# A change to a kernel

A Trainium2 kernel in Tile for eight cores. Each change is traced through the code before it is run; then its result is given, and at the end why.

## The inputs

From the reference program:

~~~python
D_MODEL = 1024
BATCH = 1
SEQ = 256
DEPTH = 2
CHUNK = 64
HEAD_DIM = 64
SSM_WIDTH = D_MODEL // 4
ATT_WIDTH = (D_MODEL - SSM_WIDTH) // 2
RET_WIDTH = D_MODEL - SSM_WIDTH - ATT_WIDTH
ATT_HEADS = ATT_WIDTH // HEAD_DIM
RET_HEADS = RET_WIDTH // HEAD_DIM
IN_COLS = 3 * ATT_WIDTH + 4 * RET_WIDTH + SSM_WIDTH
ATT_LEFT_CHUNKS = 8
ATT_BAND = (ATT_LEFT_CHUNKS + 1) * CHUNK
REL_CLIP = 256
ROPE_BASE = 10000.0
SSM_GROUP = 16
SSM_GROUPS = SSM_WIDTH // SSM_GROUP
SSM_STATE = 64
PEER_HEADS = 8
PEER_TOPK = 16
PEER_NKEYS = 128
PEER_QDIM = 256
PEER_N = PEER_NKEYS * PEER_NKEYS
PEER_BLOCK = 128
EPS = 1e-6
kernel_name = 'hybrid_streaming_encoder_block'
~~~

The reference program's inputs, by name, type and shape, before any split over the cores:

~~~text
x: bfloat16 [1, 256, 1024]
c: bfloat16 [1, 1024]
w_ada: bfloat16 [2, 1024, 6144]
b_ada: bfloat16 [2, 6144]
norm_mix: bfloat16 [2, 1024]
norm_ffn: bfloat16 [2, 1024]
w_in: bfloat16 [2, 1024, 2944]
rel_bias: bfloat16 [2, 6, 513]
ssm_lambda_re: bfloat16 [2, 16, 64]
ssm_lambda_im: bfloat16 [2, 16, 64]
ssm_log_dt: bfloat16 [2, 16]
ssm_b_re: bfloat16 [2, 16, 64, 16]
ssm_b_im: bfloat16 [2, 16, 64, 16]
ssm_c_re: bfloat16 [2, 16, 16, 64]
ssm_c_im: bfloat16 [2, 16, 16, 64]
ssm_d: bfloat16 [2, 256]
w_glu: bfloat16 [2, 256, 512]
merge_gain: bfloat16 [2, 1024]
w_out: bfloat16 [2, 1024, 1024]
peer_w_q: bfloat16 [2, 1024, 2048]
peer_subkeys: bfloat16 [2, 8, 2, 128, 128]
peer_u: bfloat16 [2, 16384, 1024]
peer_v: bfloat16 [2, 16384, 1024]
final_norm: bfloat16 [1024]
~~~

## The kernel

This version passes the check below. Parts that the changes do not touch are left out, as marked.

~~~python
import math
import numpy as np
import concourse.bass as bass
from concourse import mybir
BF = mybir.dt.bfloat16
F32 = mybir.dt.float32
U32 = mybir.dt.uint32
AL = mybir.AluOpType
AF = mybir.ActivationFunctionType
AX = mybir.AxisListType
GROUP = [list(range(8))]
EPS = 1e-6
HEAD_SLOTS = (0, 2, 3, 4, 6, 7)
CAND = ((0, 0, 1, 16), (16, 1, 3, 8), (40, 4, 4, 3), (52, 8, 8, 1))
MAGIC = float(1.5 * 2 ** 23)
TWO_PI = 6.283185
def input_shard_spec():
    e = ("core_a", "core_b", "hbm")
    return {
        "x": (None, e, None),
        "ssm_lambda_re": (None, e, None),
        "ssm_lambda_im": (None, e, None),
# ... lines 23 to 48 left out
    sel = np.zeros((48, 3, 240), np.float32)
# ... lines 50 to 53 left out
def kernel(tc, ins, outs, dbg=None):
    nc = tc.nc
    V, S, P, T, SP = nc.vector, nc.scalar, nc.gpsimd, nc.tensor, nc.sync
# ... lines 57 to 61 left out
    pid = SP.partition_id()
    hsel = (pid * 3) // 4
    cp = tc.sbuf_pool(name="const", bufs=1)
    wk = tc.sbuf_pool(name="work", bufs=1)
    pp = tc.psum_pool(name="ps", bufs=6)
    pu = tc.psum_pool(name="pu", bufs=2)
    E = mybir.EngineType
    with cp as cp, wk as wk, pp as pp, pu as pu, tc.manual_schedule(engines={E.PE, E.DVE, E.Activation, E.SP}):
        def ps_tile(shape, dt=F32, name="ps"):
            n = int(np.prod(shape[1:]))
            t = pp.tile([128, 2048 // mybir.dt.size(dt)], dt, name=name, tag="ps")
            a = t[0:shape[0], 0:n]
            if len(shape) == 3:
                a = a.rearrange("p (a b) -> p a b", a=shape[1])
            elif len(shape) == 4:
                a = a.rearrange("p (a b c) -> p a b c", a=shape[1], b=shape[2])
            return a
        def exchange(dst, src, mode, pat):
            with tc.collective(replica_groups=GROUP, shared_outs=[dst], sems=1) as cc:
                (r,) = cc.sems
                inc = cc.remote_dma_broadcast_einops(dst, src, remote_sem=r, **{mode: pat})
                cc.wait_inc(r, inc, acquire=[dst])
        idf = cp.tile([128, 128], F32, name="idf")
        idb = cp.tile([128, 128], BF, name="idb")
        P.memset(idf[:], 0.0)
        P.affine_select(out=idf[:], in_=idf[:], compare_op=AL.not_equal, fill=1.0, base=0,
                        pattern=[[-1, 128]], channel_multiplier=1)
        rowc = wk.tile([8, 128], BF, name="rowc", tag="snd")
        S.dma_start(out=rowc[:], in_=ins["c"][0].rearrange("(k p) -> k p", p=128))
        xs = cp.tile([128, 256], F32, name="xs0")
        xb = cp.tile([128, 256], BF, name="xb")
        for q in range(4):
            (S if q % 2 else SP).dma_start(out=xb[32 * q:32 * q + 32, :], in_=ins["x"][0][:, q * 256:(q + 1) * 256])
        rows = wk.tile([44, 128], BF, name="rows", tag="snd2")
        lamr = cp.tile([2, 3, 128], BF, name="lamr")
        ldt2 = cp.tile([2, 2], BF, name="ldt2")
        drow = cp.tile([2, 32], BF, name="drow")
        P.dma_start(out=lamr[:, 0, :], in_=ins["ssm_lambda_re"].rearrange("l g p -> l (g p)"))
        P.dma_start(out=lamr[:, 1, :], in_=ins["ssm_lambda_im"].rearrange("l g p -> l (g p)"))
        P.dma_start(out=ldt2[:], in_=ins["ssm_log_dt"][:, :])
        P.dma_start(out=drow[:], in_=ins["ssm_d"][:, :])
        braw = cp.tile([128, 2, 2, 16], BF, name="braw")
        cn = cp.tile([32, 2, 2, 128], BF, name="cn")
        P.memset(cn[:], 0.0)
        for ri, nm in enumerate(("ssm_b_re", "ssm_b_im")):
            P.dma_start(out=braw[:, :, ri, :], in_=ins[nm].rearrange("l g p c -> (g p) l c"))
        for ri, nm in enumerate(("ssm_c_re", "ssm_c_im")):
            for g in range(2):
                P.dma_start(out=cn[16 * g:16 * g + 16, :, ri, 64 * g:64 * g + 64], in_=ins[nm][:, g].rearrange("l c p -> c l p"))
        def wada_src(l):
            return ins["w_ada"][l].rearrange("(k p) c -> p k c", p=128)
        def load_wada_a(l):
            wa = wk.tile([128, 8, 768], BF, name=f"wa{l}", tag="wa")
            for k in range(0, 8, 4):
                SP.dma_start(out=wa[:, k:k + 4, 0:256], in_=wada_src(l)[:, k:k + 4, 0:2048][:, :, bass.ds(pid * 256, 256)])
            return wa
        def load_wada_b(l, wa, gate=None):
            if gate is not None:
                V.tensor_copy(wa[0:1, 0, 256:257], gate)
            for k in range(0, 8, 2):
                SP.dma_start(out=wa[:, k:k + 2, 256:768], in_=wada_src(l)[:, k:k + 2, 2048:6144][:, :, bass.ds(pid * 512, 512)])
        def load_win(l, gate=None):
            wt = cp.tile([128, 8, 608], BF, name=f"wt{l}", tag="wt", bufs=1)
            if gate is not None:
                V.tensor_copy(wt[0:1, 0, 448:449], gate)
            w = ins["w_in"][l].rearrange("(k p) c -> p k c", p=128)
            def sec(dst, base):
                SP.dma_start(out=wt[:, :, dst:dst + 64], in_=w[:, :, base:base + 384][:, :, bass.ds(hsel * 64, 64)])
            SP.dma_start(out=wt[:, :, 448:480], in_=w[:, :, 2688:2944][:, :, bass.ds(pid * 32, 32)])
            for dst, base in ((128, 1152), (192, 1536), (0, 0), (64, 384), (256, 768), (320, 1920), (384, 2304)):
                sec(dst, base)
            return wt
        def swap_win(wt):
            sv = wt[:, :, 128:256].rearrange("p k (s h j) -> p k s h j", s=2, h=2)
            dv = wt[:, :, 480:608].rearrange("p k (s h j) -> p k s h j", s=2, h=2)
            for h in range(2):
                S.copy(dv[:, :, :, h, :], sv[:, :, :, 1 - h, :])
        rels = {}
        def load_rel(l):
            rr = wk.tile([128, 256], BF, name=f"rr{l}", tag="rr", bufs=1)
            b = ins["rel_bias"][l][bass.ds(hsel, 1), 129:385]
            src = bass.AP(b.tensor, b.offset, [[1, 128], [1, 256]], runtime_checks=b.runtime_checks)
            SP.dma_start(out=rr[:], in_=src)
            rels[l] = rr
        relb = []
        def make_rel(l):
            bt = cp.tile([128, 384], F32, name=f"bt{l}")
            f = rels[l][:]
            st = f.ap[0][0]
            def rev(off, n):
                return bass.AP(f.tensor, f.offset + off, [[st, 128], [-1, n]])
            S.copy(bt[:, 0:128], rev(127, 128))
            S.copy(bt[:, 128:384], rev(255, 256))
            P.memset(bt[0:64, 64:128], -1e30)
            P.memset(bt[0:64, 320:384], -1e30)
            relb.append(bt)
        wa0 = load_wada_a(0)
        for l in range(2):
            SP.dma_start(out=rows[6 * l:6 * l + 2, :],
                         in_=ins["b_ada"][l, 0:2048][bass.ds(pid * 256, 256)].rearrange("(k p) -> k p", p=128))
            SP.dma_start(out=rows[6 * l + 2:6 * l + 6, :],
                         in_=ins["b_ada"][l, 2048:6144][bass.ds(pid * 512, 512)].rearrange("(k p) -> k p", p=128))
        SP.dma_start(out=rows[12:28, :], in_=ins["norm_mix"].rearrange("l (k p) -> (l k) p", p=128))
        SP.dma_start(out=rows[28:44, :], in_=ins["norm_ffn"].rearrange("l (k p) -> (l k) p", p=128))
        wts = [load_win(0)]
        rot = cp.tile([128, 2, 256], F32, name="rot")
        dec = cp.tile([128, 384], F32, name="dec")
        def load_tabs(gate):
            V.tensor_copy(rot[0:1, 0, 0:1], gate)
            SP.dma_start(out=rot[:], in_=rot_d[:, :, :])
            load_rel(0)
            SP.dma_start(out=dec[:], in_=dec_d[:, :, :].rearrange("h p c -> p h c")[:, bass.ds(hsel, 1), :])
            load_small()
            SP.dma_start(out=selr[:], in_=sel_d[:, :, :])
        rowm = cp.tile([16, 128], BF, name="rowm")
        sel = cp.tile([48, 3, 240], BF, name="sel")
        fnb = cp.tile([128, 256], BF, name="fnb")
        def load_small():
            for l in range(2):
                o = 8 * l
                SP.dma_start(out=rowm[o:o + 6, 0:64], in_=ins["merge_gain"][l][0:384].rearrange("(k p) -> k p", p=64))
                SP.dma_start(out=rowm[o:o + 6, 64:128], in_=ins["merge_gain"][l][384:768].rearrange("(k p) -> k p", p=64))
                SP.dma_start(out=rowm[o + 6:o + 8, :], in_=ins["merge_gain"][l][768:1024].rearrange("(k p) -> k p", p=128))
        selr = wk.tile([48, 3, 240], F32, name="selr", tag="z1")
        def load_late():
            for q in range(4):
                SP.dma_start(out=fnb[32 * q:32 * q + 32, :],
                             in_=ins["final_norm"][q * 256:(q + 1) * 256].unsqueeze(0).broadcast_to([32, 256]))
        nhalf = cp.tile([128, 8], F32, name="nhalf")
        P.memset(nhalf[:], -0.5)
        onesb = cp.tile([128, 1], BF, name="onesb")
        P.memset(onesb[:], 1.0)
        trow = cp.tile([128, 256], F32, name="trow")
        P.iota(trow[:], [[1, 256]], base=0, channel_multiplier=0, allow_small_or_imprecise_dtypes=True)
        V.tensor_copy(idb[:], idf[:])
        sblk = cp.tile([128, 128], F32, name="sblk")
        V.tensor_reduce(out=sblk[:, 0:32], in_=idf[:].rearrange("p (q t) -> p t q", q=4), axis=AX.X, op=AL.add)
        V.tensor_scalar(out=sblk[:, 0:32], in0=sblk[:, 0:32], scalar1=1.0 / 1024, scalar2=None, op0=AL.mult)
        for q in range(1, 4):
            V.tensor_copy(sblk[:, 32 * q:32 * q + 32], sblk[:, 0:32])
        def load_wout(l, gate=None):
            wo = cp.tile([128, 8, 1024], BF, name=f"wo{l}", tag="wo", bufs=1)
            w = ins["w_out"][l]
            wr = w[0:768, :].rearrange("(s n p) c -> s p n c", p=64, s=2)
            wg = wk.tile([32, 8, 512], BF, name=f"wg{l}", tag="wg")
            if gate is not None:
                V.tensor_copy(wg[0:1, 0, 0:1], gate)
            SP.dma_start(out=wg[:], in_=ins["w_glu"][l].rearrange("(r p) c -> p r c", p=32))
            for n in range(2):
                SP.dma_start(out=wo[:, 6 + n, :], in_=w[768 + 128 * n:896 + 128 * n, :])
            for s in range(2):
                for n in range(0, 6, 2):
                    SP.dma_start(out=wo[64 * s:64 * s + 64, n:n + 2, :], in_=wr[s, :, n:n + 2, :])
            return wo, wg
        def scale_wout(l, wo):
            for k in range(6, 8):
                V.tensor_scalar(out=wo[:, k, :], in0=wo[:, k, :], scalar1=colm[:, 8 * l + k:8 * l + k + 1],
                                scalar2=None, op0=AL.mult)
        def load_wq(l):
            wq = cp.tile([128, 8, 256], BF, name=f"wq{l}", tag="wqh", bufs=1)
            src = ins["peer_w_q"][l].rearrange("(k p) c -> p k c", p=128)
            for k in range(0, 8, 4):
                SP.dma_start(out=wq[:, k:k + 4, :], in_=src[:, k:k + 4, :])
            sk = wk.tile([128, 2, 128], BF, name="sk", tag="sk")
            SP.dma_start(out=sk[:], in_=ins["peer_subkeys"][l][0].rearrange("s k d -> k s d"))
            return wq, sk
        def prep_sk(l, sk):
            skT = cp.tile([128, 2, 128], BF, name=f"skT{l}", tag="skT", bufs=1)
            pt = pu.tile([128, 8, 128], BF, name="pt", tag="pu")
            for i in range(2):
                T.transpose(pt[:, i, :], sk[:, i, :], idb[:])
            S.copy(skT[:], pt[:, 0:2, :])
            return skT
        def bulk(dst, i, src):
            if i % 3 == 2:
                SP.dma_start(out=dst[0:64, i, :], in_=src[0:64])
                SP.dma_start(out=dst[64:128, i, :], in_=src[64:128])
            else:
                SP.dma_start(out=dst[:, i, :], in_=src)
        class UStream:
            def __init__(self, l, auto):
                self.l, self.q, self.nd, self.nt, self.uT, self.auto, self.land = l, [], 0, 0, None, auto, None
            def dma(self, gate=None):
                if self.auto:
                    self.auto -= 1
                    ur = wk.tile([128, 1024], BF, name="ur", tag="ur", bufs=3)
                    if gate is not None:
                        V.tensor_copy(ur[0:1, 0:1], gate)
                    SP.dma_start(out=ur[:], in_=ins["peer_u"][self.l][self.nd * 128:(self.nd + 1) * 128, :])
                    self.q.append(ur[:])
                    self.nd += 1
            live = False
            def pre(self, gate):
                self.live = True
                for n in range(3):
                    self.dma(gate if n == 0 else None)
            def landing(self, gate, n):
                if self.land is None:
                    self.land = cp.tile([128, 16, 1024], BF, name=f"ul{self.l}", tag="vt", bufs=1)
                if gate is not None:
                    V.tensor_copy(self.land[0:1, self.nd, 0:1], gate)
                for _ in range(n):
                    i = self.nd
                    bulk(self.land, i, ins["peer_u"][self.l][i * 128:(i + 1) * 128, :])
                    self.q.append(self.land[:, i, :])
                    self.nd += 1
            def step(self, engs):
                for e in engs:
                    if self.uT is None:
                        self.uT = cp.tile([128, 16, 8, 128], BF, name=f"uT{self.l}", tag="uT", bufs=1)
                    ur = self.q.pop(0)
                    pt = pu.tile([128, 8, 128], BF, name="pt", tag="pu")
                    for k in range(8):
                        T.transpose(pt[:, k, :], ur[:, k * 128:(k + 1) * 128], idb[:])
                    if e == "v":
                        V.tensor_copy(self.uT[:, self.nt, :, :], pt[:])
                    elif e == "s":
                        S.copy(self.uT[:, self.nt, :, :], pt[:])
                    else:
                        V.tensor_copy(self.uT[:, self.nt, 0:5, :], pt[:, 0:5, :])
                        S.copy(self.uT[:, self.nt, 5:8, :], pt[:, 5:8, :])
                    self.nt += 1
                    if self.live:
                        self.dma()
        def load_v(l, gate):
            vt = cp.tile([128, 16, 1024], BF, name=f"vt{l}", tag="vt", bufs=1)
            V.tensor_copy(vt[0:1, 0, 0:1], gate)
            src = ins["peer_v"][l].rearrange("(i p) c -> p i c", p=128)
            for i in range(16):
                bulk(vt, i, src[:, i, :])
            return vt
        us0 = UStream(0, 4)
        cps = ps_tile([128, 8], BF)
        T.transpose(cps, rowc[:], idb[0:8, 0:8])
        ccol = cp.tile([128, 2, 8], F32, name="ccol")
        V.tensor_copy(ccol[:, 0, :], cps)
        S.activation(ccol[:, 1, :], ccol[:, 0, :], AF.Tanh, scale=0.5)
        V.tensor_scalar(out=ccol[:, 1, :], in0=ccol[:, 1, :], scalar1=0.5, scalar2=0.5, op0=AL.mult, op1=AL.add)
        cond = cp.tile([128, 8], BF, name="cond")
        V.tensor_tensor(out=cond[:], in0=ccol[:, 1, :], in1=ccol[:, 0, :], op=AL.mult)
        V.tensor_copy(xs[:], xb[:])
        cols = cp.tile([128, 44], F32, name="cols")
        def make_cols():
            cp2 = ps_tile([128, 44], BF)
            T.transpose(cp2, rows[:], idb[0:44, 0:44])
            V.tensor_copy(cols[:], cp2)
        wk1 = cp.tile([1, 2], F32, name="wk1")
        def warm_gelu():
            S.activation(wk1[:, 0:1], nhalf[0:1, 0:1], AF.Gelu_apprx_tanh)
        def mod_mm(l, wa, part):
            c0, n = ((0, 2), (2, 4))[part]
            pm = ps_tile([128, n])
            for k in range(8):
                for t in range(n):
                    T.matmul(pm[:, t:t + 1], lhsT=wa[:, k, (c0 + t) * 128:(c0 + t + 1) * 128], rhs=cond[:, k:k + 1],
                             start=(k == 0 and t == 0), stop=(k == 7), skip_group_check=True)
            mc = cp.tile([128, n], F32, name=f"mc{l}{part}")
            V.tensor_tensor(out=mc[:], in0=pm, in1=cols[:, 6 * l + c0:6 * l + c0 + n], op=AL.add)
            ma = cp.tile([128, 8, n], F32, name=f"ma{l}{part}")
            exchange(ma[:], mc[:], "repeat", "R p f -> S p R f")
            return ma[:].rearrange("p r f -> p (r f)")
        def mod_ab1(l, m):
            a = cp.tile([128, 8], F32, name=f"a1{l}")
            V.scalar_tensor_tensor(out=a[:], in0=m[:, 8:16], scalar=1.0, in1=cols[:, 12 + 8 * l:20 + 8 * l],
                                   op0=AL.add, op1=AL.mult)
            return dict(A1=a[:], B1=m[:, 0:8])
        def mod_ab2(l, m):
            a = cp.tile([128, 8], F32, name=f"a2{l}")
            V.scalar_tensor_tensor(out=a[:], in0=m[:, 16:24], scalar=1.0, in1=cols[:, 28 + 8 * l:36 + 8 * l],
                                   op0=AL.add, op1=AL.mult)
            mods[l].update(A2=a[:], B2=m[:, 8:16])
        def mod_g(l, m, gi):
            o = (0, 24)[gi]
            gb = wk.tile([128, 2, 4, 32], F32, name="gb", tag="gb")
            P.tensor_copy(gb[:], m[:, o:o + 8].rearrange("p (q b) -> p b q", b=2).unsqueeze(3).broadcast_to([128, 2, 4, 32]))
            def fin():
                gp = ps_tile([128, 2, 128])
                for b in range(2):
                    T.matmul(gp[:, b, :], lhsT=gb[:, b].rearrange("p q t -> p (q t)"), rhs=idf[:], start=True, stop=True)
                g = cp.tile([128, 256], F32, name=f"g{l}{gi}", tag=f"g{gi}", bufs=1)
                S.copy(g[:], gp.rearrange("p b f -> p (b f)"))
                mods[l][f"G{gi + 1}"] = g
            return fin
        colm = cp.tile([128, 16], F32, name="colm")
        mgain = []
        def merge_cols():
            cpm = ps_tile([128, 16], BF)
            T.transpose(cpm, rowm[:], idb[0:16, 0:16])
            S.copy(colm[:], cpm)
            for l in range(2):
                mgt = cp.tile([128, 8], F32, name=f"mgain{l}")
                P.memset(mgt[:], 0.0)
                for a, b, n in ((0, 0, 1), (2, 1, 3), (6, 4, 2)):
                    P.tensor_copy(mgt[:, a:a + n], colm[:, 8 * l + b:8 * l + b + n])
                mgain.append(mgt)
        def frac(dst, src, tmp, eng):
            eng.tensor_scalar(out=tmp, in0=src, scalar1=MAGIC, scalar2=MAGIC, op0=AL.add, op1=AL.subtract)
            eng.tensor_tensor(out=dst, in0=src, in1=tmp, op=AL.subtract)
        ssmw = {}
        sc = cp.tile([128, 16, 2], F32, name="sc")
        dt_, mag, th, fr, t0, t1, sn, cs, den, nr, fre, fim, nfim, tq = [sc[:, j, :] for j in range(14)]
        dcol = cp.tile([32, 2], F32, name="dcol")
        def ssm_scalars():
            V.tensor_copy(lamr[:, 2, :].rearrange("l (g p) -> l g p", g=2), ldt2[:].unsqueeze(2).broadcast_to([2, 2, 64]))
            lps = ps_tile([128, 4, 2], BF)
            for j in range(3):
                T.transpose(lps[:, j, :], lamr[:, j, :], idb[0:2, 0:2])
            T.transpose(lps[0:32, 3, :], drow[:], idb[0:2, 0:2])
            lam = cp.tile([128, 3, 2], F32, name="lam")
            V.tensor_copy(lam[:], lps[:, 0:3, :])
            V.tensor_copy(dcol[:], lps[0:32, 3, :])
            lr, li = lam[:, 0, :], lam[:, 1, :]
            S.activation(dt_, lam[:, 2, :], AF.Exp)
            V.tensor_tensor(out=t0, in0=lr, in1=dt_, op=AL.mult)
            S.activation(mag, t0, AF.Exp)
            V.tensor_tensor(out=th, in0=li, in1=dt_, op=AL.mult)
            V.tensor_scalar(out=th, in0=th, scalar1=1.0 / (2 * math.pi), scalar2=None, op0=AL.mult)
            frac(fr, th, t1, V)
            yield
            S.activation(sn, fr, AF.Sin, scale=TWO_PI)
            V.tensor_scalar(out=tq, in0=fr, scalar1=0.25, scalar2=None, op0=AL.add)
            frac(cs, tq, t1, V)
            S.activation(cs, cs, AF.Sin, scale=TWO_PI)
            V.tensor_tensor(out=sn, in0=sn, in1=mag, op=AL.mult)
            V.tensor_tensor(out=cs, in0=cs, in1=mag, op=AL.mult)
            V.tensor_scalar(out=nr, in0=cs, scalar1=-1.0, scalar2=None, op0=AL.add)
            V.tensor_tensor(out=den, in0=lr, in1=lr, op=AL.mult)
            V.tensor_tensor(out=t1, in0=li, in1=li, op=AL.mult)
            V.tensor_tensor(out=den, in0=den, in1=t1, op=AL.add)
            V.reciprocal(den, den)
            V.tensor_tensor(out=t0, in0=nr, in1=lr, op=AL.mult)
            V.tensor_tensor(out=t1, in0=sn, in1=li, op=AL.mult)
            V.tensor_tensor(out=t0, in0=t0, in1=t1, op=AL.add)
            V.tensor_tensor(out=fre, in0=t0, in1=den, op=AL.mult)
            V.tensor_tensor(out=t0, in0=sn, in1=lr, op=AL.mult)
            V.tensor_tensor(out=t1, in0=nr, in1=li, op=AL.mult)
            V.tensor_tensor(out=t0, in0=t0, in1=t1, op=AL.subtract)
            V.tensor_tensor(out=fim, in0=t0, in1=den, op=AL.mult)
            V.tensor_scalar(out=nfim, in0=fim, scalar1=-1.0, scalar2=None, op0=AL.mult)
        def gate(dst, src):
            V.tensor_copy(dst, src)
        def ssm_table(l):
            ph = wk.tile([128, 256], F32, name="ph", tag="junk")
            pr = wk.tile([128, 256], F32, name="pr", tag="c1")
            ct = cp.tile([128, 256], F32, name=f"ct{l}")
            ss = cp.tile([128, 2, 256], F32, name=f"ss{l}")
            V.tensor_scalar(out=ph[:], in0=trow[:], scalar1=fr[:, l:l + 1], scalar2=None, op0=AL.mult)
            frac(ph[:], ph[:], pr[:], V)
            V.tensor_scalar(out=ct[:], in0=ph[:], scalar1=0.25, scalar2=None, op0=AL.add)
            frac(ct[:], ct[:], pr[:], V)
            S.activation(ss[:, 0, :], ph[:], AF.Sin, scale=-TWO_PI)
            S.activation(ss[:, 1, :], ph[:], AF.Sin, scale=TWO_PI)
            yield
            S.activation(ct[:], ct[:], AF.Sin, scale=TWO_PI)
            bb = wk.tile([128, 2, 32], BF, name="bb", tag="bb")
            P.memset(bb[:], 0.0)
            bt_ = wk.tile([128, 2, 16], F32, name="bt_", tag="bt_")
            V.tensor_scalar(out=bt_[:, 0, :], in0=braw[:, l, 1, :], scalar1=nfim[:, l:l + 1], scalar2=None, op0=AL.mult)
            V.tensor_scalar(out=bt_[:, 1, :], in0=braw[:, l, 0, :], scalar1=fim[:, l:l + 1], scalar2=None, op0=AL.mult)
            for ri in range(2):
                for g in range(2):
                    s = slice(64 * g, 64 * g + 64)
                    V.scalar_tensor_tensor(out=bb[s, ri, 16 * g:16 * g + 16], in0=braw[s, l, ri, :], scalar=fre[s, l:l + 1],
                                           in1=bt_[s, ri, :], op0=AL.mult, op1=AL.add)
            ssmw[l] = (ct, ss, bb)
        def ssm_mats(l):
            ct, ss, bb = ssmw[l]
            bps = ps_tile([32, 2, 128], BF)
            for ri in range(2):
                T.transpose(bps[:, ri, :], bb[:, ri, :], idb[:])
            bT = cp.tile([32, 2, 128], BF, name=f"bT{l}")
            V.tensor_copy(bT[:], bps)
            cps2 = ps_tile([128, 2, 32], BF)
            for ri in range(2):
                T.transpose(cps2[:, ri, :], cn[:, l, ri, :], idb[0:32, 0:32])
            cT = cp.tile([128, 4, 32], BF, name=f"cT{l}")
            for j, (ri, sg_) in enumerate(((0, 1.0), (0, -1.0), (1, -1.0), (1, 1.0))):
                V.tensor_scalar(out=cT[:, j, :], in0=cps2[:, ri, :], scalar1=sg_, scalar2=None, op0=AL.mult)
            dd = cp.tile([32, 32], BF, name=f"dd{l}")
            V.tensor_scalar(out=dd[:], in0=idf[0:32, 0:32], scalar1=dcol[:, l:l + 1], scalar2=None, op0=AL.mult)
            ssmw[l] = (ct, ss, mag[:, l:l + 1], bT, cT, dd)
        def rstd_of(x):
            junk = wk.tile([128, 256], F32, name="junk", tag="junk")
            ssum = wk.tile([128, 1], F32, name="ssum", tag="ssum", bufs=2)
            S.activation(junk[:], x, AF.Square, accum_out=ssum[:])
            mp = ps_tile([128, 1])
            T.matmul(mp, lhsT=sblk[:], rhs=ssum[:], start=True, stop=True)
            ms = wk.tile([128, 1], F32, name="ms", tag="ms", bufs=2)
            V.tensor_scalar(out=ms[:], in0=mp, scalar1=EPS, scalar2=None, op0=AL.add)
            rs = wk.tile([128, 1], F32, name="rs", tag="rs", bufs=2)
            P.tensor_tensor(out=rs[:], in0=ms[:], in1=nhalf[:, 0:1], op=AL.pow)
            return rs
        def norm_pt(x, hook=lambda: None):
            rs = rstd_of(x[:])
            hook()
            xn = wk.tile([128, 256], BF, name="xn", tag="xn")
            V.tensor_scalar(out=xn[:], in0=x[:], scalar1=rs[:], scalar2=None, op0=AL.mult)
            pt = ps_tile([128, 2, 128], BF)
            for b in range(2):
                T.transpose(pt[:, b, :], xn[:, b * 128:(b + 1) * 128], idb[:])
            return pt
        def norm_ag(pt, A, B):
            ht = wk.tile([128, 4, 2, 32], BF, name="ht", tag="ht")
            tmp = wk.tile([128, 2, 4, 32], F32, name="tmp", tag="tmp")
            def bc(c):
                return c.rearrange("p (q b) -> p b q", b=2).unsqueeze(3).broadcast_to([128, 2, 4, 32])
            V.tensor_tensor(out=tmp[:], in0=pt.rearrange("p b (q t) -> p b q t", q=4), in1=bc(A), op=AL.mult)
            V.tensor_tensor(out=ht[:].rearrange("p q b t -> p b q t"), in0=tmp[:], in1=bc(B), op=AL.add)
            ha = wk.tile([128, 8, 8, 32], BF, name="ha", tag="ha")
            exchange(ha[:].rearrange("p r k t -> p r (k t)"), ht[:].rearrange("p q b t -> p (q b t)"), "repeat", "R p f -> S p R f")
            return ha
        def mixer(l, ha, wt, hk):
            bt, dl = relb[l], dec
            ct, ss, mg, bT, cT, dd = ssmw[l]
            pz = ps_tile([32, 256])
            for k in range(8):
                T.matmul(pz, lhsT=wt[:, k, 448:480], rhs=ha[:, :, k, :], start=(k == 0), stop=(k == 7))
            uT = wk.tile([32, 256], BF, name="uTs", tag="uTs")
# ... lines 480 to 488 left out
            z1 = wk.tile([128, 2, 256], F32, name="z1", tag="z1")
            z2 = wk.tile([128, 2, 256], F32, name="z2", tag="z2")
            zz = wk.tile([128, 2, 256], F32, name="zz", tag="zz")
# ... lines 492 to 498 left out
            qk = wk.tile([64, 512], BF, name="qk", tag="qk")
# ... lines 500 to 508 left out
            t1 = wk.tile([128, 2, 256], F32, name="t1", tag="t1")
            V.tensor_tensor(out=t1[:], in0=pr, in1=rot[:], op=AL.mult)
            def scan(ri):
                V.tensor_tensor_scan(out=zz[:, ri, :], data0=mg.broadcast_to([128, 256]), data1=z1[:, ri, :], initial=0.0,
                                     op0=AL.mult, op1=AL.add)
            scan(0)
            xz = wk.tile([128, 4, 256], BF, name="xz", tag="xz")
# ... lines 516 to 518 left out
            qr = wk.tile([64, 2, 256], BF, name="qr", tag="qr")
# ... lines 520 to 526 left out
            vv = wk.tile([128, 2, 128], BF, name="vv", tag="vv")
            gt = wk.tile([128, 2, 64], F32, name="gt", tag="gt")
# ... lines 529 to 531 left out
            sa = wk.tile([128, 384], F32, name="sa", tag="sa")
            V.scalar_tensor_tensor(out=sa[:], in0=sp, scalar=0.125, in1=bt[:], op0=AL.mult, op1=AL.add)
            mx = wk.tile([128, 6], F32, name="mx", tag="mx")
            pb = wk.tile([128, 384], BF, name="pb", tag="pb")
            AB = ((0, 128), (128, 384))
# ... lines 537 to 545 left out
            snd2 = wk.tile([32, 8, 32], BF, name="snd2", tag="snd2")
            S.activation(snd2[:].rearrange("p s t -> p (s t)"), pys, AF.Gelu_apprx_tanh)
            sT = wk.tile([32, 8, 32], BF, name="sT", tag="sT")
# ... lines 549 to 552 left out
            sd = wk.tile([128, 384], BF, name="sd", tag="sd")
# ... lines 554 to 560 left out
            bs = wk.tile([128, 2, 6], F32, name="bs", tag="bs")
            mv = wk.tile([128, 2, 2], F32, name="mv", tag="mv")
            yr = wk.tile([128, 2, 64], F32, name="yr", tag="yr")
# ... lines 564 to 567 left out
            rv = wk.tile([128, 2], F32, name="rv", tag="rv")
# ... lines 569 to 576 left out
            yb = wk.tile([128, 2, 64], BF, name="yb", tag="yb")
# ... lines 578 to 581 left out
            pT = wk.tile([128, 3, 128], BF, name="pT", tag="pT")
# ... lines 583 to 586 left out
            snd = wk.tile([128, 8, 32], BF, name="snd", tag="snd")
# ... lines 588 to 593 left out
            mT = wk.tile([128, 8, 32], BF, name="mT", tag="mT")
# ... lines 595 to 597 left out
        def merge(l, mT, sT, wo, wg, x, hk):
# ... lines 599 to 602 left out
            sg = wk.tile([128, 2, 32], F32, name="sg", tag="sg")
# ... lines 604 to 606 left out
            so = wk.tile([128, 2, 32], BF, name="so", tag="so")
            V.scalar_tensor_tensor(out=so[:], in0=sg[:], scalar=1.0, in1=pzg[:, 0:2, :], op0=AL.add, op1=AL.mult)
            sq2 = wk.tile([128, 2, 32], BF, name="sq2", tag="sq2")
# ... lines 610 to 616 left out
            rs_ = wk.tile([128, 1], F32, name="rs_", tag="rs_")
# ... lines 618 to 624 left out
            sq = wk.tile([64, 8, 32], BF, name="sq", tag="sq")
            V.tensor_tensor(out=sq[:], in0=mT[0:64], in1=mT[0:64], op=AL.mult)
            mTg = wk.tile([128, 8, 32], BF, name="mTg", tag="mTg")
# ... lines 628 to 633 left out
            rr_ = wk.tile([128, 1], F32, name="rr_", tag="rr_")
            V.tensor_scalar(out=rr_[:], in0=pst[:, 0:1], scalar1=1.0 / 384, scalar2=EPS, op0=AL.mult, op1=AL.add)
            P.tensor_tensor(out=rr_[:], in0=rr_[:], in1=nhalf[:, 0:1], op=AL.pow)
            c2 = wk.tile([128, 256], F32, name="c2", tag="tmp")
# ... lines 638 to 648 left out
            c1 = wk.tile([128, 256], F32, name="c1", tag="c1")
# ... lines 650 to 653 left out
            x2 = cp.tile([128, 256], F32, name=f"xm{l}", tag="x", bufs=2)
            V.tensor_tensor(out=x2[:], in0=c1[:], in1=c2[:], op=AL.add)
            return x2
        def u_gen(l, ha, uT, act):
            for i2 in range(8):
                up = pu.tile([128, 2, 256], F32, name="up", tag="pu")
                for i in range(2):
                    for k in range(8):
                        T.matmul(up[:, i, :], lhsT=uT[:, 2 * i2 + i, k, :], rhs=ha[:, :, k, :], start=(k == 0), stop=(k == 7))
                        if i == 1 and k == 7:
                            S.activation(act[:, 2 * i2:2 * i2 + 2, :], up[:], AF.Gelu_apprx_tanh)
                        yield
        def route(l, ha, wq, skT, us, tail, plan5, plan6, after_pk=lambda t: None):
            act = wk.tile([128, 16, 256], BF, name="act", tag="act")
            gen = u_gen(l, ha, us.uT, act)
            def ug(n):
                for _ in range(n):
                    next(gen, None)
# ... lines 672 to 675 left out
            qT = wk.tile([128, 2, 256], BF, name="qT", tag="qT")
# ... lines 677 to 684 left out
            pk1 = wk.tile([128, 2, 2, 128], F32, name="pk1", tag="z1")
# ... lines 686 to 688 left out
            tv = wk.tile([128, 2, 2, 16], F32, name="tv", tag="tv")
            scr = wk.tile([128, 2, 2, 128], F32, name="scr", tag="zz")
# ... lines 691 to 697 left out
            tiu = wk.tile([128, 64], U32, name="tiu", tag="tiu")
            tif = wk.tile([128, 2, 2, 16], BF, name="tif", tag="tif")
            cd = wk.tile([128, 2, 60], F32, name="cd", tag="cd")
# ... lines 701 to 708 left out
            bv = wk.tile([128, 2, 16], F32, name="bv", tag="bv")
            sc2 = wk.tile([128, 2, 60], F32, name="sc2", tag="sc2")
# ... lines 711 to 716 left out
            gd = wk.tile([128, 2, 16], F32, name="gd", tag="gd")
            ge = wk.tile([128, 2, 16], F32, name="ge", tag="ge")
            V.tensor_tensor(out=gd[:], in0=bv[:], in1=bv[:, :, 0:1].broadcast_to([128, 2, 16]), op=AL.subtract)
            S.activation(ge[:], gd[:], AF.Tanh, scale=0.5)
            ru = wk.tile([128, 2, 32], U32, name="ru", tag="ru")
# ... lines 722 to 724 left out
            rk = wk.tile([128, 2, 32], BF, name="rk", tag="rk")
            V.tensor_copy(rk[:], ru[:])
            pkb = wk.tile([128, 2, 48], BF, name="pkb", tag="pkb")
            eqs = {}
            for s in (1, 0):
                eq = wk.tile([128, 16, 32], BF, name="eq", tag=("xz", "t1")[s])
# ... lines 731 to 734 left out
            g2 = wk.tile([128, 2, 16], F32, name="g2", tag="g2")
            sm = wk.tile([128, 2, 2], F32, name="sm", tag="sm")
            def dec_sum(s):
                with nc.allow_low_precision(reason="one nonzero integer below 128 in each sum"):
                    V.tensor_reduce(out=pkb[:, :, 16 + 16 * s:32 + 16 * s], in_=eqs[s][:].rearrange("p r (b k) -> p b k r", b=2), axis=AX.X, op=AL.add)
# ... lines 740 to 751 left out
            pks = wk.tile([48, 8, 32], BF, name="pks", tag="pks")
            V.tensor_copy(pks[:].rearrange("p s t -> p (s t)"), pkp)
            pkr = wk.tile([48, 8, 32], BF, name="pkr", tag="pkr")
# ... lines 755 to 762 left out
            pkT = wk.tile([128, 3, 32], BF, name="pkT", tag="pkT")
# ... lines 764 to 767 left out
            oab = cp.tile([128, 2, 128, 32], BF, name="oab", tag="wo", bufs=1)
            gs = wk.tile([128, 2, 128, 16], BF, name="gs", tag="gs")
            gr = wk.tile([128, 2, 8, 256], BF, name="gr", tag="wg")
            def bc(ty, w):
                return pkT[:, ty, w].unsqueeze(1).broadcast_to([128, 128, 16])
# ... lines 773 to 792 left out
        def combine(l, act, gr, vt, x, pre):
# ... lines 794 to 798 left out
            vs = wk.tile([128, 8, 256], BF, name="vs", tag="wg")
# ... lines 800 to 808 left out
            vr = wk.tile([128, 8, 256], BF, name="vr", tag="ha")
            exchange(vr[:], vs[:], "rearrange", "R p S f -> S p R f")
            return vr
        def residual(l, vr, x):
            pz = ps_tile([128, 256])
            for r in range(8):
                T.matmul(pz, lhsT=idb[:], rhs=vr[:, r, :], start=(r == 0), stop=(r == 7))
            t = wk.tile([128, 256], F32, name="vt_", tag="c1")
            V.tensor_tensor(out=t[:], in0=pz, in1=mods[l]["G2"][:], op=AL.mult)
            x2 = cp.tile([128, 256], F32, name=f"xe{l}", tag="x", bufs=2)
            V.tensor_tensor(out=x2[:], in0=t[:], in1=x[:], op=AL.add)
            return x2
        mods = {}
        scal = ssm_scalars()
        next(scal)
        pt = norm_pt(xs)
        make_cols()
        maa = mod_mm(0, wa0, 0)
        next(scal, None)
        load_tabs(maa[0:1, 0:1])
        mods[0] = mod_ab1(0, maa)
        ha = norm_ag(pt, mods[0]["A1"], mods[0]["B1"])
        load_wada_b(0, wa0, ha[0:1, 0, 0, 0:1])
        tab = ssm_table(0)
        next(tab)
        next(tab, None)
        ssm_mats(0)
        swap_win(wts[0])
        make_rel(0)
        merge_cols()
        warm_gelu()
        iota_k = cp.tile([128, 2, 128], U32, name="iota_k")
        P.iota(iota_k[:], [[0, 2], [1, 128]], base=0, channel_multiplier=0)
        code = cp.tile([128, 2, 60], U32, name="code")
        for o, a0, na, nb_ in CAND:
            P.iota(code[:, :, o:o + na * nb_], [[0, 2], [16, na], [1, nb_]], base=16 * a0, channel_multiplier=0)
        io16 = cp.tile([128, 16, 32], BF, name="io16")
        P.iota(io16[:], [[1, 16], [0, 32]], base=0, channel_multiplier=0, allow_small_or_imprecise_dtypes=True)
        iob = cp.tile([128, 128, 16], BF, name="iob")
        P.iota(iob[:], [[1, 128], [0, 16]], base=0, channel_multiplier=0, allow_small_or_imprecise_dtypes=True)
        P.tensor_copy(sel[:], selr[:])
        x = xs
        st = {}
        us0.landing(ha[0:1, 0, 0, 0:1], 8)
        st["wo"] = load_wout(0)
        def hooks(us, plan, extra):
            def f(n):
                us.step(plan.get(n, ""))
                if n in extra:
                    extra[n]()
            return f
        def mod0b():
            mab = mod_mm(0, wa0, 1)
            mod_ab2(0, mab)
            st["g"] = mod_g(0, mab, 0)
            st["mab"] = mab
        def after0():
            st["g"]()
            scale_wout(0, st["wo"][0])
            st["g"] = mod_g(0, st["mab"], 1)
        def late_g(l):
            st["g"]()
        def got_mT0():
            us0.landing(st["mT"][0:1, 0, 0:1], 1)
            st["wq"] = load_wq(0)
            us0.landing(None, 3)
            us0.pre(None)
            us0.live = False
        hk = hooks(us0, {1: "s", 3: "vsv", 4: "s", 5: "ss"}, {1: mod0b, 3: after0, 9: got_mT0})
        st["mT"], sT = mixer(0, ha, wts[0], hk)
        x = merge(0, st["mT"], sT, *st["wo"], x, hk)
        dbg("xm0", x[:])
        pt = norm_pt(x, lambda: us0.step("s"))
        ha = norm_ag(pt, mods[0]["A2"], mods[0]["B2"])
        st["skT"] = prep_sk(0, st["wq"][1])
        us0.step("vsvs")
        st["g"]()
        us0.live = True
        vt = load_v(0, ha[0:1, 0, 0, 0:1])
        load_late()
        us1 = UStream(1, 7)
        def after_pk0(pkT):
            us1.pre(pkT[0:1, 0, 0:1])
        def tail0():
            us1.step("vsvs")
            wts.append(load_win(1, st["gr"][0:1, 1, 0, 0:1]))
            st["wa"] = load_wada_a(1)
            load_wada_b(1, st["wa"])
            load_rel(1)
        gr, act = route(0, ha, st["wq"][0], st["skT"], us0, tail0, "sss", "s", after_pk0)
        def pre0():
            tab = ssm_table(1)
            next(tab)
            next(tab, None)
            swap_win(wts[1])
            make_rel(1)
            warm_gelu()
        vr = combine(0, act, gr, vt, x, pre0)
        maa = mod_mm(1, st["wa"], 0)
# ... lines 908 to 912 left out
        pt = norm_pt(x, lambda: us1.step("s"))
        mods[1] = mod_ab1(1, maa)
        ha = norm_ag(pt, mods[1]["A1"], mods[1]["B1"])
# ... lines 916 to 922 left out
        def after1():
            st["g"]()
            scale_wout(1, st["wo"][0])
            st["g"] = mod_g(1, mab, 1)
            st["skT"] = prep_sk(1, st["wq"][1])
# ... lines 928 to 930 left out
        pt = norm_pt(x, lambda: us1.step("s"))
        ha = norm_ag(pt, mods[1]["A2"], mods[1]["B2"])
# ... lines 933 to 938 left out
        rs = rstd_of(x[:])
        fo = wk.tile([128, 256], BF, name="fo", tag="xn")
        V.scalar_tensor_tensor(out=fo[:], in0=x[:], scalar=rs[:], in1=fnb[:], op0=AL.mult, op1=AL.mult)
        fa = wk.tile([128, 8, 256], BF, name="fa", tag="ha")
# ... lines 943 to 946 left out
~~~

## The check

Each version is built for the chip and then run in the instruction-level simulator with its race detector on. The run must end, and the outputs must be finite and agree with the reference within bounds. A version can fail by a data race, a semaphore race, a deadlock, NaN or inf, wrong values, a read of memory that it has not written, or a refusal by the build. The simulator fills memory that was never written with NaN and refuses most reads of bytes that still belong to an earlier tile. Tile gives a tile its slot at its first write; tiles of one tag take their slots in the order in which the code first writes them, while other ready work may be reordered; a deadlock over slots is found when the kernel is built.

## Change 1, to the kernel above

~~~diff
--- before.py
+++ after.py
@@ -92,22 +92,33 @@
         xb = cp.tile([128, 256], BF, name="xb")
         for q in range(4):
             (S if q % 2 else SP).dma_start(out=xb[32 * q:32 * q + 32, :], in_=ins["x"][0][:, q * 256:(q + 1) * 256])
-        rows = wk.tile([44, 128], BF, name="rows", tag="snd2")
+        rows = wk.tile([38, 128], BF, name="rows", tag="snd2")
+        S.dma_start(out=rows[6:22, :], in_=ins["norm_mix"].rearrange("l (k p) -> (l k) p", p=128))
+        S.dma_start(out=rows[22:38, :], in_=ins["norm_ffn"].rearrange("l (k p) -> (l k) p", p=128))
+        rowsb = wk.tile([6, 128], BF, name="rowsb", tag="qT")
         lamr = cp.tile([2, 3, 128], BF, name="lamr")
         ldt2 = cp.tile([2, 2], BF, name="ldt2")
         drow = cp.tile([2, 32], BF, name="drow")
+        P.dma_start(out=ldt2[:], in_=ins["ssm_log_dt"][:, :])
         P.dma_start(out=lamr[:, 0, :], in_=ins["ssm_lambda_re"].rearrange("l g p -> l (g p)"))
         P.dma_start(out=lamr[:, 1, :], in_=ins["ssm_lambda_im"].rearrange("l g p -> l (g p)"))
-        P.dma_start(out=ldt2[:], in_=ins["ssm_log_dt"][:, :])
         P.dma_start(out=drow[:], in_=ins["ssm_d"][:, :])
         braw = cp.tile([128, 2, 2, 16], BF, name="braw")
         cn = cp.tile([32, 2, 2, 128], BF, name="cn")
+        nhalf = cp.tile([128, 8], F32, name="nhalf")
+        P.memset(nhalf[:], -0.5)
+        onesb = cp.tile([128, 1], BF, name="onesb")
+        P.memset(onesb[:], 1.0)
+        trow = cp.tile([128, 256], F32, name="trow")
+        P.iota(trow[:], [[1, 256]], base=0, channel_multiplier=0, allow_small_or_imprecise_dtypes=True)
         P.memset(cn[:], 0.0)
-        for ri, nm in enumerate(("ssm_b_re", "ssm_b_im")):
-            P.dma_start(out=braw[:, :, ri, :], in_=ins[nm].rearrange("l g p c -> (g p) l c"))
-        for ri, nm in enumerate(("ssm_c_re", "ssm_c_im")):
-            for g in range(2):
-                P.dma_start(out=cn[16 * g:16 * g + 16, :, ri, 64 * g:64 * g + 64], in_=ins[nm][:, g].rearrange("l c p -> c l p"))
+        def load_bc():
+            for ri, nm in enumerate(("ssm_b_re", "ssm_b_im")):
+                SP.dma_start(out=braw[:, :, ri, :], in_=ins[nm].rearrange("l g p c -> (g p) l c"))
+            for ri, nm in enumerate(("ssm_c_re", "ssm_c_im")):
+                for g in range(2):
+                    SP.dma_start(out=cn[16 * g:16 * g + 16, :, ri, 64 * g:64 * g + 64],
+                                 in_=ins[nm][:, g].rearrange("l c p -> c l p"))
         def wada_src(l):
             return ins["w_ada"][l].rearrange("(k p) c -> p k c", p=128)
         def load_wada_a(l):
@@ -156,22 +167,17 @@
             P.memset(bt[0:64, 320:384], -1e30)
             relb.append(bt)
         wa0 = load_wada_a(0)
-        for l in range(2):
-            SP.dma_start(out=rows[6 * l:6 * l + 2, :],
-                         in_=ins["b_ada"][l, 0:2048][bass.ds(pid * 256, 256)].rearrange("(k p) -> k p", p=128))
-            SP.dma_start(out=rows[6 * l + 2:6 * l + 6, :],
-                         in_=ins["b_ada"][l, 2048:6144][bass.ds(pid * 512, 512)].rearrange("(k p) -> k p", p=128))
-        SP.dma_start(out=rows[12:28, :], in_=ins["norm_mix"].rearrange("l (k p) -> (l k) p", p=128))
-        SP.dma_start(out=rows[28:44, :], in_=ins["norm_ffn"].rearrange("l (k p) -> (l k) p", p=128))
+        def load_bada(l, dst):
+            SP.dma_start(out=dst[0:2, :], in_=ins["b_ada"][l, 0:2048][bass.ds(pid * 256, 256)].rearrange("(k p) -> k p", p=128))
+            SP.dma_start(out=dst[2:6, :], in_=ins["b_ada"][l, 2048:6144][bass.ds(pid * 512, 512)].rearrange("(k p) -> k p", p=128))
+        load_bada(0, rows)
         wts = [load_win(0)]
         rot = cp.tile([128, 2, 256], F32, name="rot")
         dec = cp.tile([128, 384], F32, name="dec")
         def load_tabs(gate):
             V.tensor_copy(rot[0:1, 0, 0:1], gate)
             SP.dma_start(out=rot[:], in_=rot_d[:, :, :])
-            load_rel(0)
             SP.dma_start(out=dec[:], in_=dec_d[:, :, :].rearrange("h p c -> p h c")[:, bass.ds(hsel, 1), :])
-            load_small()
             SP.dma_start(out=selr[:], in_=sel_d[:, :, :])
         rowm = cp.tile([16, 128], BF, name="rowm")
         sel = cp.tile([48, 3, 240], BF, name="sel")
@@ -183,16 +189,14 @@
                 SP.dma_start(out=rowm[o:o + 6, 64:128], in_=ins["merge_gain"][l][384:768].rearrange("(k p) -> k p", p=64))
                 SP.dma_start(out=rowm[o + 6:o + 8, :], in_=ins["merge_gain"][l][768:1024].rearrange("(k p) -> k p", p=128))
         selr = wk.tile([48, 3, 240], F32, name="selr", tag="z1")
+        load_rel(0)
+        load_bc()
+        load_small()
+        load_bada(1, rowsb)
         def load_late():
             for q in range(4):
                 SP.dma_start(out=fnb[32 * q:32 * q + 32, :],
                              in_=ins["final_norm"][q * 256:(q + 1) * 256].unsqueeze(0).broadcast_to([32, 256]))
-        nhalf = cp.tile([128, 8], F32, name="nhalf")
-        P.memset(nhalf[:], -0.5)
-        onesb = cp.tile([128, 1], BF, name="onesb")
-        P.memset(onesb[:], 1.0)
-        trow = cp.tile([128, 256], F32, name="trow")
-        P.iota(trow[:], [[1, 256]], base=0, channel_multiplier=0, allow_small_or_imprecise_dtypes=True)
         V.tensor_copy(idb[:], idf[:])
         sblk = cp.tile([128, 128], F32, name="sblk")
         V.tensor_reduce(out=sblk[:, 0:32], in_=idf[:].rearrange("p (q t) -> p t q", q=4), axis=AX.X, op=AL.add)
@@ -300,11 +304,16 @@
         cond = cp.tile([128, 8], BF, name="cond")
         V.tensor_tensor(out=cond[:], in0=ccol[:, 1, :], in1=ccol[:, 0, :], op=AL.mult)
         V.tensor_copy(xs[:], xb[:])
-        cols = cp.tile([128, 44], F32, name="cols")
+        cols = cp.tile([128, 38], F32, name="cols")
+        colb = cp.tile([128, 6], F32, name="colb")
         def make_cols():
-            cp2 = ps_tile([128, 44], BF)
-            T.transpose(cp2, rows[:], idb[0:44, 0:44])
+            cp2 = ps_tile([128, 38], BF)
+            T.transpose(cp2, rows[:], idb[0:38, 0:38])
             V.tensor_copy(cols[:], cp2)
+        def make_colb():
+            cp2 = ps_tile([128, 6], BF)
+            T.transpose(cp2, rowsb[:], idb[0:6, 0:6])
+            V.tensor_copy(colb[:], cp2)
         wk1 = cp.tile([1, 2], F32, name="wk1")
         def warm_gelu():
             S.activation(wk1[:, 0:1], nhalf[0:1, 0:1], AF.Gelu_apprx_tanh)
@@ -316,18 +325,18 @@
                     T.matmul(pm[:, t:t + 1], lhsT=wa[:, k, (c0 + t) * 128:(c0 + t + 1) * 128], rhs=cond[:, k:k + 1],
                              start=(k == 0 and t == 0), stop=(k == 7), skip_group_check=True)
             mc = cp.tile([128, n], F32, name=f"mc{l}{part}")
-            V.tensor_tensor(out=mc[:], in0=pm, in1=cols[:, 6 * l + c0:6 * l + c0 + n], op=AL.add)
+            V.tensor_tensor(out=mc[:], in0=pm, in1=(cols, colb)[l][:, c0:c0 + n], op=AL.add)
             ma = cp.tile([128, 8, n], F32, name=f"ma{l}{part}")
             exchange(ma[:], mc[:], "repeat", "R p f -> S p R f")
             return ma[:].rearrange("p r f -> p (r f)")
         def mod_ab1(l, m):
             a = cp.tile([128, 8], F32, name=f"a1{l}")
-            V.scalar_tensor_tensor(out=a[:], in0=m[:, 8:16], scalar=1.0, in1=cols[:, 12 + 8 * l:20 + 8 * l],
+            V.scalar_tensor_tensor(out=a[:], in0=m[:, 8:16], scalar=1.0, in1=cols[:, 6 + 8 * l:14 + 8 * l],
                                    op0=AL.add, op1=AL.mult)
             return dict(A1=a[:], B1=m[:, 0:8])
         def mod_ab2(l, m):
             a = cp.tile([128, 8], F32, name=f"a2{l}")
-            V.scalar_tensor_tensor(out=a[:], in0=m[:, 16:24], scalar=1.0, in1=cols[:, 28 + 8 * l:36 + 8 * l],
+            V.scalar_tensor_tensor(out=a[:], in0=m[:, 16:24], scalar=1.0, in1=cols[:, 22 + 8 * l:30 + 8 * l],
                                    op0=AL.add, op1=AL.mult)
             mods[l].update(A2=a[:], B2=m[:, 8:16])
         def mod_g(l, m, gi):
@@ -371,6 +380,7 @@
             V.tensor_copy(lam[:], lps[:, 0:3, :])
             V.tensor_copy(dcol[:], lps[0:32, 3, :])
             lr, li = lam[:, 0, :], lam[:, 1, :]
+            yield
             S.activation(dt_, lam[:, 2, :], AF.Exp)
             V.tensor_tensor(out=t0, in0=lr, in1=dt_, op=AL.mult)
             S.activation(mag, t0, AF.Exp)
@@ -389,6 +399,7 @@
             V.tensor_tensor(out=t1, in0=li, in1=li, op=AL.mult)
             V.tensor_tensor(out=den, in0=den, in1=t1, op=AL.add)
             V.reciprocal(den, den)
+            yield
             V.tensor_tensor(out=t0, in0=nr, in1=lr, op=AL.mult)
             V.tensor_tensor(out=t1, in0=sn, in1=li, op=AL.mult)
             V.tensor_tensor(out=t0, in0=t0, in1=t1, op=AL.add)
@@ -411,8 +422,8 @@
             frac(ct[:], ct[:], pr[:], V)
             S.activation(ss[:, 0, :], ph[:], AF.Sin, scale=-TWO_PI)
             S.activation(ss[:, 1, :], ph[:], AF.Sin, scale=TWO_PI)
+            S.activation(ct[:], ct[:], AF.Sin, scale=TWO_PI)
             yield
-            S.activation(ct[:], ct[:], AF.Sin, scale=TWO_PI)
             bb = wk.tile([128, 2, 32], BF, name="bb", tag="bb")
             P.memset(bb[:], 0.0)
             bt_ = wk.tile([128, 2, 16], F32, name="bt_", tag="bt_")
@@ -454,6 +465,8 @@
         def norm_pt(x, hook=lambda: None):
             rs = rstd_of(x[:])
             hook()
+            return norm_fin(x, rs)
+        def norm_fin(x, rs):
             xn = wk.tile([128, 256], BF, name="xn", tag="xn")
             V.tensor_scalar(out=xn[:], in0=x[:], scalar1=rs[:], scalar2=None, op0=AL.mult)
             pt = ps_tile([128, 2, 128], BF)
@@ -820,33 +833,39 @@
             return x2
         mods = {}
         scal = ssm_scalars()
+        pt = norm_pt(xs, lambda: next(scal))
         next(scal)
-        pt = norm_pt(xs)
         make_cols()
         maa = mod_mm(0, wa0, 0)
-        next(scal, None)
-        load_tabs(maa[0:1, 0:1])
-        mods[0] = mod_ab1(0, maa)
-        ha = norm_ag(pt, mods[0]["A1"], mods[0]["B1"])
-        load_wada_b(0, wa0, ha[0:1, 0, 0, 0:1])
         tab = ssm_table(0)
         next(tab)
-        next(tab, None)
-        ssm_mats(0)
-        swap_win(wts[0])
-        make_rel(0)
-        merge_cols()
-        warm_gelu()
+        next(scal)
         iota_k = cp.tile([128, 2, 128], U32, name="iota_k")
         P.iota(iota_k[:], [[0, 2], [1, 128]], base=0, channel_multiplier=0)
         code = cp.tile([128, 2, 60], U32, name="code")
         for o, a0, na, nb_ in CAND:
             P.iota(code[:, :, o:o + na * nb_], [[0, 2], [16, na], [1, nb_]], base=16 * a0, channel_multiplier=0)
+        mods[0] = mod_ab1(0, maa)
+        ha = norm_ag(pt, mods[0]["A1"], mods[0]["B1"])
+        next(scal, None)
+        next(tab, None)
+        swap_win(wts[0])
+        ssm_mats(0)
+        make_rel(0)
+        merge_cols()
+        make_colb()
+        warm_gelu()
+        load_tabs(ha[0:1, 0, 0, 0:1])
+        load_wada_b(0, wa0)
         io16 = cp.tile([128, 16, 32], BF, name="io16")
-        P.iota(io16[:], [[1, 16], [0, 32]], base=0, channel_multiplier=0, allow_small_or_imprecise_dtypes=True)
         iob = cp.tile([128, 128, 16], BF, name="iob")
-        P.iota(iob[:], [[1, 128], [0, 16]], base=0, channel_multiplier=0, allow_small_or_imprecise_dtypes=True)
-        P.tensor_copy(sel[:], selr[:])
+        def late_consts(gate):
+            V.tensor_copy(io16[0:1, 0, 0:1], gate)
+            V.tensor_copy(iob[0:1, 0, 0:1], gate)
+            V.tensor_copy(sel[0:1, 0, 0:1], gate)
+            P.iota(io16[:], [[1, 16], [0, 32]], base=0, channel_multiplier=0, allow_small_or_imprecise_dtypes=True)
+            P.iota(iob[:], [[1, 128], [0, 16]], base=0, channel_multiplier=0, allow_small_or_imprecise_dtypes=True)
+            P.tensor_copy(sel[:], selr[:])
         x = xs
         st = {}
         us0.landing(ha[0:1, 0, 0, 0:1], 8)
@@ -883,6 +902,7 @@
         st["skT"] = prep_sk(0, st["wq"][1])
         us0.step("vsvs")
         st["g"]()
+        late_consts(ha[0:1, 0, 0, 0:1])
         us0.live = True
         vt = load_v(0, ha[0:1, 0, 0, 0:1])
         load_late()
~~~

### Trace

1. The hunks, in order.
 - `rows` shrinks to [38,128], still tag "snd2". Its norm rows load from `S` into 6:22 and 22:38. `rowsb` [6,128] is new, tag "qT". The `ldt2` load moves up, the `nhalf`, `onesb` and `trow` fills move up, and the `braw`/`cn` loads become `load_bc` on `SP`.
 - `load_bada` replaces the bias loop. `load_rel` and `load_small` leave `load_tabs`, and `selr` stays in it.
 - `load_rel(0)`, `load_bc()`, `load_small()` and `load_bada(1, rowsb)` are issued after `selr` is named (tag "z1").
 - `cols` becomes 38 wide. `colb` and `make_colb` are new, and the indices in `mod_mm`, `mod_ab1` and `mod_ab2` shift.
 - `ssm_scalars` gains two yields, one `Sin` moves before the yield in `ssm_table`, and `norm_pt` is split.
 - The prologue is reordered. `load_tabs` is gated on `ha`, and `load_wada_b` loses its gate.
 - `late_consts` takes the iotas of `io16` and `iob` and `P.tensor_copy(sel[:], selr[:])`, and is called after layer 0's second `norm_ag`.

2. Rows and columns. `load_bada(0, rows)` writes 0:2 and 2:6, and the `S` loads write 6:22 and 22:38, so all 38 rows are filled before `T.transpose(cp2, rows[:], idb[0:38, 0:38])`. For l=0 `mod_ab1` reads columns 6:14, and for l=1 14:22. `mod_ab2` reads 22:30 and 30:38. These are the norm_mix and norm_ffn rows, eight per layer. `mod_mm` with part 1 reads `c0:c0+n` = 2:6 of `cols` or `colb`, and both have six bias columns. The indices agree.

3. Is `colb` written before it is read? `make_colb()` runs in the prologue, and `(cols, colb)[l]` with l=1 is first read in `mod_mm(1, ...)` after `combine`. `rowsb` is filled by `load_bada(1, rowsb)` and read by `make_colb`. The later tile of tag "qT" belongs to `route`, much later, so the slot is free by then. This closes on call order.

4. The generators. The hook in `norm_pt(xs, ...)` runs `scal` to the yield after `lr, li`. The next call runs to the yield after `frac(fr, th, t1, V)`. Then `ssm_table(0)` starts and reads `fr`, which exists. The third `next(scal)` ends after `V.reciprocal(den, den)`. `next(scal, None)` finishes `fre`, `fim` and `nfim`, and only then does `next(tab, None)` read `nfim[:, l:l + 1]` and `fre[s, l:l + 1]`. `ssm_mats(0)` follows, so `ssmw[0]` holds its triple. For layer 1, `pre0` calls `next` twice, which still exhausts the one-yield `ssm_table`.

5. Moved loads. `cn` is zeroed by `P.memset(cn[:], 0.0)` before `load_bc` writes its blocks from `SP`. Both are tracked writes to one tile, so Tile orders them. `braw` is read in `ssm_table`'s second half and `cn` in `ssm_mats`, both after `load_bc` in code. `rels[0]` is set by `load_rel(0)` before `make_rel(0)`. `rowm` is filled by `load_small` before `merge_cols`. `nhalf` is filled before `rstd_of`. No first read comes too early here.

6. The ungated `load_wada_b(0, wa0)` writes `wa[:, k:k + 2, 256:768]`. Part 0 of `mod_mm` reads only columns 0:256, and `mod0b` in the mixer hook reads the rest later, so the data is there.

7. `late_consts` and its readers. `io16`, `iob` and `sel` are `cp` tiles, whose visible uses would be in `route`, called after `late_consts`; the exact lines in `route` are left out. The gate copies write one element each on `V`, and the `P` fills overwrite them in tracked order. What remains is the source, `selr`, which is not a constant tile.

8. Lifetime of `selr`. It is declared `selr = wk.tile([48, 3, 240], F32, name="selr", tag="z1")` in `wk`, opened with `bufs=1`. So tag "z1" has one slot. Its first write is in `load_tabs`: `SP.dma_start(out=selr[:], in_=sel_d[:, :, :])`. Its last read is now in `late_consts`: `P.tensor_copy(sel[:], selr[:])`. Which other tiles take this tag in between?

9. `mixer` has `z1 = wk.tile([128, 2, 256], F32, name="z1", tag="z1")`, and `scan(0)` reads it as `data1=z1[:, ri, :]` on `V`. Its writer lies in lines left out, but the scan makes a write before that point necessary. `mixer(0, ...)` is called after `load_tabs` and before `late_consts`. In the earlier version the `sel` copy stood before `mixer`, so `selr` was finished when `z1` wanted the slot.

10. Following the order by hand after the change. Slot "z1" count is 1.
 - `load_tabs` writes `selr`: slot occupied, 0 free.
 - `mixer(0)` first writes `z1`: it needs the release of `selr`, which waits for every accessor of `selr`.
 - The outstanding accessor is `P.tensor_copy(sel[:], selr[:])`.
 - That copy follows the tracked write `V.tensor_copy(sel[0:1, 0, 0:1], gate)`, and the gate is `ha[0:1, 0, 0, 0:1]`.
 - This `ha` is the second one, from `norm_ag(pt, mods[0]["A2"], mods[0]["B2"])`, with `pt = norm_pt(x, ...)` and `x = merge(0, st["mT"], ...)`.
 - `st["mT"]` comes from `mixer(0, ...)`.

11. Can the copy escape the cycle by running early? The `P` engine is not among the manually scheduled engines `{E.PE, E.DVE, E.Activation, E.SP}`, so it could move, but the gate write into `sel` precedes it as a data dependency. The gate write is on DVE, behind the mixer's and merge's DVE work in code order, and its input depends on them as well. Could `z1` take the slot before `selr`? Tiles of one tag are first written in code order, and `load_tabs(ha[...])` precedes `mixer`. Neither way opens. Thus `z1` waits for `selr`'s reader, and that reader waits for the result of `z1`.

12. Remaining places. `ph` and `pr` use tags "junk" and "c1": the `junk` tile of `rstd_of(xs)` is done before `ph`, and `pr` has its last use in the first half of `ssm_table`. The "ha" slot sees nothing new in kind: the first `ha` is released after `mixer`. The "ps" pool has six slots, and `pt` is held across `make_cols` and `mod_mm`, each a short-lived tile, so it does not run out. `late_consts` takes no new space.

13. Weighing. The values, indices and new names hold up. The slot cycle on tag "z1" is certain on every schedule, because it is made of data dependencies and one slot, and a slot deadlock is met when the kernel is built, before any value is computed. The forecast is a deadlock, with `z1` of layer 0's `mixer` waiting on `selr`.

Verdict before the run: it deadlocks (chance of passing: 3 in 100).

### Result

The version deadlocked.

~~~text
concourse.bass_interp.DeadlockException: Deadlock detected!
Tile z1_424 (needed by I-428, InstTensorTensor from kernel.py::507) is waiting for a slot of tag 'z1' (without tag= or offset=, a tile's tag is its name) of pool 'work' (bufs=1); all of that tag's slots are held by selr_163.
If the tiles on a line above must be live at the same time, raise bufs= for their tag or give some of them another tag.
Core 0, ins I-429, InstTensorTensor from kernel.py::508 deadlocked waiting for instruction I-428, InstTensorTensor from kernel.py::507 to complete in instruction I-429
Core 0, ins I-507, InstTensorTensor from kernel.py::521 deadlocked waiting for instruction I-428, InstTensorTensor from kernel.py::507 to complete in instruction I-507
Core 0, ins I-509, InstTensorTensor from kernel.py::523 deadlocked waiting for instruction I-507, InstTensorTensor from kernel.py::521 to start in instruction I-509
Core 0, ins I-510, InstTensorScalarPtr from kernel.py::525 deadlocked waiting for instruction I-428, InstTensorTensor from kernel.py::507 to complete in instruction I-510
Core 0, ins I-510, InstTensorScalarPtr from kernel.py::525 deadlocked waiting for instruction I-507, InstTensorTensor from kernel.py::521 to complete in instruction I-510
Core 0, ins I-510, InstTensorScalarPtr from kernel.py::525 deadlocked waiting for instruction I-509, InstTensorTensor from kernel.py::523 to start in instruction I-510
Core 0, ins I-512, InstTensorTensor from kernel.py::529 deadlocked waiting for instruction I-510, InstTensorScalarPtr from kernel.py::525 to complete in instruction I-512
Core 0, ins I-513, InstTensorTensor from kernel.py::530 deadlocked waiting for instruction I-510, InstTensorScalarPtr from kernel.py::525 to complete in instruction I-513
Core 0, ins I-514, InstTensorScalarPtr from kernel.py::525 deadlocked waiting for instruction I-429, InstTensorTensor from kernel.py::508 to complete in instruction I-514
Core 0, ins I-514, InstTensorScalarPtr from concourse/kerne
~~~

## Trying a fix

Step 10 found it: `z1_424`, needed by I-428 at line 507, waits for tag 'z1' (bufs=1), held by `selr_163` until the gated copy in `late_consts`. The printed message is cut. `selr` needs a slot first wanted after that copy: "gs", written in `route`, is large enough.

~~~diff
--- before.py
+++ after.py
@@ -189,5 +189,5 @@
                 SP.dma_start(out=rowm[o:o + 6, 64:128], in_=ins["merge_gain"][l][384:768].rearrange("(k p) -> k p", p=64))
                 SP.dma_start(out=rowm[o + 6:o + 8, :], in_=ins["merge_gain"][l][768:1024].rearrange("(k p) -> k p", p=128))
-        selr = wk.tile([48, 3, 240], F32, name="selr", tag="z1")
+        selr = wk.tile([48, 3, 240], F32, name="selr", tag="gs")
         load_rel(0)
         load_bc()
~~~

`selr` takes 2880 bytes per partition and `gs` 8192, so the slot does not grow. The mixer's `z1` no longer meets `selr`, and layer 0's `gs` follows the `sel` copy, which needs nothing from `route`. The late constants keep their place. `rowsb` on "qT" is read by `make_colb` before `route`. The remaining risk is a second fault that the deadlock hid, perhaps a reader in left-out lines; passing is much likelier. Chance of passing: 89 in 100.

The patched version passed the check.

The run confirms that retagging `selr` alone lets this version through the build and the simulator's check; the patched version was not run on a chip. The patch cures the fault and keeps the late copy. That no left-out line writes `gs` earlier was likely rather than seen. The printed code shows no other place to mend.

## Why change 1 failed

What decides the case is Tile's release rule: a tile gives its slot back only after all its accessors. That the tag has a single slot comes from `bufs=1` on the pool. Before the change the `sel` copy stood ahead of the mixer and carried no gate, so `selr` was released first.

On a chip. The build stops while the instructions are being ordered, so no program exists and nothing reaches a chip.

The trace in hindsight. The forecast was right, for the right cause. Steps 8 to 10 decided it: the one slot, the two tenants, and the gate on the second `ha`. The result names the same pair and settles the doubt of step 11, whether the copy could escape early. Step 9 inferred the writer of `z1` from left-out lines; the message supplies it. Step 10 goes through `st["mT"]`, but how the mixer's outputs depend on `z1` lies partly in left-out lines. On the printed code the cycle is closed by the DVE order of step 11: DVE is scheduled manually, and the gate copy stands behind the mixer's work there. So the printed code does not show the cycle to be made of data dependencies and one slot alone, as step 13 has it. Step 7 left the readers of `sel` in `route` unseen, and step 12's claim about the "ps" slots rests on a partial view; the patched version, which passed with the tag of `selr` changed and nothing else, shows no fault there under this check. The trace named no second fault.

To carry over. When a change delays the last read of a staging tile, list every other tile of its tag first written in between, and check whether the delayed read depends on one of them, through its new gate, another input or the order of its engine, while the tag has too few slots to hold both.
